# A change to a kernel

A Trainium2 kernel in raw Bass. Each change is traced through the code before it is run; then its result is given, and at the end why.

## The inputs

From the reference program:

~~~python
D_MODEL = 1024
BATCH = 1
SEQ = 256
DEPTH = 2
N_MIXERS = 2
N_POOL_LAYERS = (DEPTH + 1) // 2
N_MOBA_LAYERS = DEPTH // 2
POOL_WINDOWS = (2, 4, 8, 16)
N_POOL_GROUPS = len(POOL_WINDOWS)
POOL_GROUP = D_MODEL // N_POOL_GROUPS
HEAD_DIM = 64
N_HEADS = D_MODEL // HEAD_DIM
MOBA_BLOCK = 256
MOBA_TOPK = 3
Q_CHUNK = 128
NUM_BUCKETS = 32
MAX_DISTANCE = 1024
D_FF = 4 * D_MODEL
EPS = 1e-6
DEPTH_2 = 1
N_META = 16
GDN_HEADS = D_MODEL // 256
GDN_DK = 128
GDN_DV = 128
FOX_HEADS = D_MODEL // 128
FOX_DH = 64
D_MIX = GDN_HEADS * GDN_DV + FOX_HEADS * FOX_DH
CONV_K = 4
CHUNK = 64
BLOCK_Q = 128
D_FF_2 = -(-8 * D_MODEL // (3 * 256)) * 256
MASK_VALUE = -1e30
GDN_QKV = 2 * GDN_HEADS * GDN_DK + GDN_HEADS * GDN_DV
IN_SIZES = (GDN_HEADS * GDN_DK, GDN_HEADS * GDN_DK, GDN_HEADS * GDN_DV, GDN_HEADS * GDN_DV,
            GDN_HEADS, GDN_HEADS,
            FOX_HEADS * FOX_DH, FOX_HEADS * FOX_DH, FOX_HEADS * FOX_DH, FOX_HEADS)
D_IN = sum(IN_SIZES)
def setup_inputs(seed=0):
    out = dict(first_inputs(seed))
    for name, value in second_inputs(seed + 1).items():
        if name != "x":
            out[name + "_2"] = value
    return out
def setup_inputs(seed=0):
    import zlib
    import numpy as np
    out = dict(_drawn_inputs(seed))
    spreads = {}
    factors = {'norm_mix': 6.763,
     'norm_mlp': 3.533,
     'pool_scale': 3.283,
     'attn_norm_w_2': 3.532,
     'gdn_norm_w_2': 22.208,
     'ffn_norm_w_2': 12.621,
     'final_norm_w_2': 23.117,
     'fgate_b_2': 2.99}
    for name, (base, spread) in spreads.items():
        noise = np.random.default_rng([zlib.crc32(name.encode()), seed]).standard_normal(out[name].shape)
        drawn = base * np.exp(spread * noise) if base else spread * noise
        out[name] = __import__('jax').numpy.asarray(drawn.astype(out[name].dtype))
    for name, factor in factors.items():
        out[name] = (out[name] * factor).astype(out[name].dtype)
    return out
~~~

## The kernel

This version passes the check below. Parts that the changes do not touch are left out, as marked.

~~~python
# ... lines 1 to 3 stand in the diff
import concourse.bass as bass
from concourse import mybir
F32 = mybir.dt.float32
F32R = mybir.dt.float32r
ALU = mybir.AluOpType
ACT = mybir.ActivationFunctionType
AX_X = mybir.AxisListType.X
P = 128
SEQ = 256
NM = SEQ // P
D = 1024
KD = D // P
META = 16
TT = META + SEQ
EPS = 1e-6
NEG = -1e30
R = 4
SLOT = 4096
HALF = SLOT // 2
# ... lines 23 to 25 left out
HEADS, DH = 16, 64
BUCKETS = 32
FH = 8
GH = 4
# ... lines 30 to 36 left out
N_WIN, T_WIN = 73, 41
N_WOUT, T_WOUT = 80, 48
N_FFN, T_FFN = 82, 50
PASSES = [(0, 0), (0, 1), (1, 0)]
def slot_of(n):
    return {40: 2, 42: 0, 44: 2}.get(n, n % R)
def landed(n):
    s = slot_of(n)
    return s, 16 * len([i for i in range(n + 1) if slot_of(i) == s])
def build(nc, a, out):
    ctx = ExitStack()
    with ctx:
# ... lines 49 to 52 left out
        raw = sb("raw", [P, R, SLOT])
        w_at = nc.sbuf_base
        wh = sb("wh", [P, 2, HALF], F32R)
        wl = sb("wl", [P, 2, HALF], F32R)
        x = sb("x", [P, NM, D])
        f_at = nc.sbuf_base
        hf = sb("hf", [P, KD, TT])
        H = sb("H", [P, KD, TT], F32R)
        L = sb("L", [P, KD, TT], F32R)
        gate = [sb(f"gate{i}", [P, D]) for i in range(2)]
        ident = sb("ident", [P, P])
# ... lines 64 to 86 left out
        stat = sb("stat", [P, 8, 4])
# ... lines 88 to 90 left out
        rsum = sb("rsum", [P, 32])
        rrec = sb("rrec", [P, 32])
# ... lines 93 to 95 left out
        def at(name, off_k, shape, dt=F32):
            n = int(np.prod(shape[1:]))
            w0 = int(off_k * 256)
            v = arena[0:shape[0], w0:w0 + n]
            if dt is not F32:
                v = v.bitcast(dt)
            if len(shape) == 3:
                v = v.rearrange("p (a b) -> p a b", a=shape[1])
            if len(shape) == 4:
                v = v.rearrange("p (a b c) -> p a b c", a=shape[1], b=shape[2])
            return v
        def fixed(base, name, off_k, shape):
            return nc.alloc_sbuf_tensor_at(name, shape, F32, offset=base + int(off_k * 1024))
        tok = at("tok", 0, [P, NM, D])
# ... lines 110 to 129 left out
        tokm = at("tokm", 32, [META, D])
        gT = at("gT", 8, [P, 12, TT + 3])
        yT = at("yT", 21.5, [P, 12, TT])
        fT = at("fT", 34.5, [P, 12, TT])
        zs = at("zs", 47.5, [P, NM, 512])
        masks = gate[0][:, :].rearrange("p (l c) -> p l c", l=8)
        ncT = at("ncT", 58, [FH, TT])
# ... lines 137 to 156 stand in the diff
        T_ = fixed(w_at, "T_", 12, [P, NM, GH, P])
        EGb = fixed(w_at, "EGb", 16, [P, NM, GH, P])
        R1m = fixed(w_at, "R1m", 24, [META, GH, P])
        Kdm = fixed(w_at, "Kdm", 26, [META, GH, P])
        qsq = fixed(w_at, "qsq", 28, [P, NM, GH, P])
        DL = at("DL", 0, [P, NM, GH, P])
        E_ = at("E_", 4, [P, NM, GH, P])
# ... lines 164 to 173 left out
        ps = ctx.enter_context(nc.psum_tensor("ps", [P, 8, 512], F32))
# ... lines 175 to 178 left out
        NAMES = """x_in c_in cc_set mod_accb mod_accu pg_set par_in rb_in oh_in f_out tb_in made ptr pcopied c_e c_s
            cpad_z cpad_set mod_rd mod_chain mod_acc mod_mm mod_col split_h split_l split_used
            gate_diag gate_mm gate_set gate_out gate_in mods_set f_mm f_sb
            sq_done rstd_done xn_done tr_done hf_done hs_h hs_l sc_chain
            pool_chain  res_mul res_add res_add1  y_done
            r_done a_done th_done tl_done
# ... lines 185 to 191 stand in the diff
        S = {n: sem(n) for n in NAMES.split()}
        wmod = [a["w_mod"][l].rearrange("(k p) n -> p k n", p=P) for l in range(2)]
        wup = [a["w_up"][l].rearrange("(k p) n -> p k n", p=P) for l in range(2)]
# ... lines 195 to 203 left out
        WIN_COLS = [0, 512, 1024, 1536, 2056, 2568, 3080]
# ... lines 205 to 212 left out
        def count(lv, g):
            return sum(len(groups(i)) for i in range(1, lv)) + g
        block = ctx.enter_context(nc.Block())
        @block.sync
        def _(e):
# ... lines 218 to 271 left out
            for i in range(2, 7):
                free_split(T_QKV + (3 if i == 5 else i - 4))
                src = wqkv[:, :, 512 * i:512 * i + 512] if i < 6 else wo[:, :, 0:512]
# ... lines 275 to 302 left out
            for i in range(9):
# ... lines 304 to 309 left out
                src = win_w[:, :, WIN_COLS[i]:WIN_COLS[i] + 512] if i < 7 else wout[:, :, 512 * (i - 7):512 * (i - 6)]
# ... lines 311 to 342 left out
        def _(e):
# ... lines 344 to 347 left out
            e.affine_select(out=ident[:, :], in_=ident[:, :], compare_op=ALU.not_equal, fill=1.0, base=0,
                            pattern=[[-1, P]], channel_multiplier=1).then_inc(S["made"], 1)
# ... lines 350 to 363 left out
            e.affine_select(out=wtri[:, :], in_=wtri[:, :], compare_op=ALU.is_ge, fill=0.0, base=-(META + P),
                            pattern=[[1, META + P + TT]], channel_multiplier=-1).then_inc(S["made2"], 1)
# ... lines 366 to 418 left out
            e.affine_select(out=masks[:, 7, :], in_=masks[:, 7, :], compare_op=ALU.is_gt, fill=0.0, base=0,
                            pattern=[[-1, P]], channel_multiplier=1).then_inc(S["made2"], 1)
            e.wait_ge(S["made2"], 9)
            def bc(col, n, w):
                return col.unsqueeze(2).broadcast_to([n, GH, w])
# ... lines 424 to 428 left out
            e.tensor_tensor(DLm[0:META], masks[0:META, 7, 0:META].unsqueeze(1).broadcast_to([META, GH, META]),
                            bc(gdec[0:META, 0, :], META, META), ALU.mult).then_inc(S["dl_p"], 1)
            e.wait_ge(S["nc_set"], 1)
            e.dma_start(forget_rows.rearrange("(h t) -> h t", h=FH), ncT).then_inc(S["nc_out"], 16)
# ... lines 433 to 436 left out
            for i in range(2):
                hs = slice(4 * i, 4 * i + 4)
                e.affine_select(out=cm0[:, hs, :], in_=cm1[:, hs, 0:META + P], compare_op=ALU.is_ge, fill=NEG, base=META,
                                pattern=[[0, 4], [-1, META + P]], channel_multiplier=1).then_inc(S["cm_set"], 1)
# ... lines 441 to 446 stand in the diff
            for m in range(NM):
                e.wait_ge(S["at_d"], 2 + m)
                e.tensor_tensor(Al[:, m], AT[:, m], ident[:, :].unsqueeze(1).broadcast_to([P, GH, P]),
# ... lines 450 to 452 left out
            for m in range(NM):
                e.tensor_tensor(AT[:, m], AT[:, m], bc(f[:, 1 + m, :], P, P), ALU.mult).then_inc(S["at_f"], 1)
            e.tensor_tensor(ATm[0:META], ATm[0:META], bc(f[0:META, 0, :], META, META), ALU.mult).then_inc(S["at_f"], 1)
            def level_mask(lv, g):
                if g < 2:
                    e.tensor_tensor(Al[:, g], AT[:, g], masks[:, lv, :].unsqueeze(1).broadcast_to([P, GH, P]),
                                    ALU.mult).then_inc(S["al_p"], 1)
                else:
                    e.tensor_tensor(Alm[0:META], ATm[0:META], masks[0:META, lv, 0:META].unsqueeze(1)
                                    .broadcast_to([META, GH, META]), ALU.mult).then_inc(S["al_p"], 1)
# ... lines 463 to 465 left out
                level_mask(0, g)
            e.wait_ge(S["silu_set"], 4)
# ... lines 468 to 479 stand in the diff
                    e.wait_ge(S["gt_d"], 2)
                    e.wait_ge(S["f_set"], 4)
                    e.wait_ge(S["rinv_set"], 1)
                    for m in range(NM):
                        e.tensor_tensor(R1[:, m], v_t[:, m], bc(nrm[:, 1, 1, 1 + m, :], P, P), ALU.mult).then_inc(S["sc_p"], 1)
                if lv == 2:
                    e.tensor_tensor(R1m[:, :, :], kv_m[:, 1], bc(nrm[0:META, 1, 1, 0, :], META, P), ALU.mult).then_inc(S["sc_p"], 1)
                    e.tensor_tensor(Kdm[:, :, :], kv_m[:, 0], bc(coef[0:META, 2, 0, :], META, P), ALU.mult).then_inc(S["sc_p"], 1)
                if lv in (3, 4):
                    m = lv - 3
                    e.tensor_tensor(R2[:, m], k_t[:, m], bc(EG[:, 1 + m, 0:4], P, P), ALU.mult).then_inc(S["sc_p"], 1)
                    e.tensor_tensor(Kd[:, m], k_t[:, m], bc(coef[:, 2, 1 + m, :], P, P), ALU.mult).then_inc(S["sc_p"], 1)
                if lv == 5:
                    for m in range(NM):
                        qT_m = yT[:, 0:GH, META + P * m:META + P * m + P]
                        e.tensor_tensor(qsq[:, m], qT_m, qT_m, ALU.mult).then_inc(S["qg_p"], 1)
                    e.wait_ge(S["eg_set"], 2)
                    for m in range(NM):
                        e.tensor_tensor(QgT[:, m], yT[:, 0:GH, META + P * m:META + P * m + P], EGb[:, m], ALU.mult
                                        ).then_inc(S["qg_p"], 1)
            for lv in range(1, 7):
                for g in groups(lv):
                    if lv > 1:
                        e.wait_ge(S["x_mm"], count(lv - 1, g) + 1)
# ... lines 504 to 509 stand in the diff
            e.wait_ge(S["cc_set"], 1)
# ... lines 511 to 523 stand in the diff
                        src = raw[:, slot, 0:words].rearrange("p (k n) -> p k n", n=512)[
                            :, 4 * (q % 2):4 * (q % 2) + 4, 256 * hb:256 * hb + 256]
# ... lines 526 to 532 stand in the diff
            nfm = [0]
            def stats(res, ready=None):
                for m in range(NM):
# ... lines 536 to 548 left out
            def to_hf(scale=None, shift=None):
                i = nfm[0]
                nfm[0] += 1
                for k in range(KD):
                    e.wait_ge(S["tr_done"], 4 * i + k // 2 + 1)
                    src = ps[:, 4 + k // 2, (k % 2) * SEQ:(k % 2 + 1) * SEQ]
                    if scale is None:
                        ins = e.activation(hf[:, k, META:TT], src, ACT.Copy)
                    elif shift is None:
                        ins = e.activation(hf[:, k, META:TT], src, ACT.Copy, scale=scale[:, k:k + 1])
                    else:
                        ins = e.activation(hf[:, k, META:TT], src, ACT.Identity,
                                           scale=scale[:, k:k + 1], bias=shift(k))
                    ins.then_inc(S["hf_done"], 1)
# ... lines 563 to 635 left out
            for h in range(HEADS):
                for m in range(NM):
                    c0, w = ((256, 128), (0, 256))[m]
# ... lines 639 to 641 left out
                    e.activation(P_sc[:, h % 2, c0:c0 + w], t_sc[:, h % 4, c0:c0 + w], ACT.Exp, scale=-1.0,
                                 bias=stat[:, 4 + m, h % 4:h % 4 + 1],
                                 accum_out=rsum[:, (h // 4) * 8 + m * 4 + h % 4:(h // 4) * 8 + m * 4 + h % 4 + 1]
# ... lines 645 to 667 left out
            e.activation(stat[0:META, 1, NM:NM + 1], stat[0:META, 0, NM:NM + 1], ACT.Sqrt, scale=1.0 / D,
                         bias=epsc[0:META, :]).then_inc(S["sqm_done"], 1)
# ... lines 670 to 733 left out
            for h in range(FH + 1):
                if h < FH:
                    for m in range(NM):
                        c0, w = ((TT, META + P), (0, TT))[m]
                        e.wait_ge(S["ft_set"], 2 * h + m + 1)
# ... lines 739 to 754 stand in the diff
            def hv(b, n=P, w=P):
                return ps[0:n, b, 0:GH * w].rearrange("p (h c) -> p h c", h=GH)
            for g in range(3):
                e.wait_ge(S["t0_mm"], g + 1)
                if g < 2:
                    e.activation(T_[:, g], hv(4 + g), ACT.Copy).then_inc(S["t0_ev"], 1)
                else:
                    e.activation(Tm[0:META], hv(6, META, META), ACT.Copy).then_inc(S["t0_ev"], 1)
            for i, (dst, src) in enumerate([(v_t[:, 0], hv(7)), (v_t[:, 1], hv(4)),
                                            (kv_m[:, 0], hv(5, META)), (kv_m[:, 1], hv(6, META))]):
                e.wait_ge(S["gt_mm"], 3 + i)
                e.activation(dst, src, ACT.Copy).then_inc(S["gt_a"], 1)
            for lv in range(1, 7):
                for g in groups(lv):
                    e.wait_ge(S["x_mm"], count(lv, g) + 1)
                    if g < 2:
# ... lines 771 to 779 stand in the diff
                    e.activation(junk_o[:, 4 * m + h, :], ps[:, m, P * h:P * h + P], ACT.Square,
                                 accum_out=onrm[:, 0, m, h:h + 1]).then_inc(S["on_sq"], 1)
                e.wait_ge(S["on_sq"], 5 * m + 4)
# ... lines 783 to 792 stand in the diff
            split(T_FFN, N_FFN % R, before(N_FFN) + 32, cols=True, qs=(2, 3))
            def g_silu(j, t):
                e.wait_ge(S["split_used"], 2 * t + 1)
# ... lines 796 to 798 left out
            def g_aTh(j, buf):
                e.wait_ge(S["ga_done"], j + 1)
                e.activation(aTh[buf][:, 0:2, :], act[:, 0:2, :], ACT.Copy).then_inc(S["gth_done"], 1)
# ... lines 802 to 827 left out
        def _(e):
# ... lines 829 to 862 left out
            def mod_halves(j, r, ks):
                base = nch[0] + 14 * (j - 2)
# ... lines 865 to 924 left out
            def rstd(m):
# ... lines 926 to 928 left out
                e.reciprocal(stat[:, 2, m:m + 1], stat[:, 1, m:m + 1]).then_inc(S["rstd_done"], 1)
                e.wait_ge(S["rstd_done"], i + 1)
            def normalise_tile(m):
                rstd(m)
                e.tensor_scalar(tok[:, m, :], x[:, m, :], stat[:, 2, m:m + 1], None, ALU.mult).then_inc(S["xn_done"], 1)
            def normalise():
# ... lines 935 to 954 stand in the diff
                            :, 4 * (q % 2):4 * (q % 2) + 4, 256 * hb:256 * hb + 256]
# ... lines 956 to 962 stand in the diff
            def residual(g, made, done, b=0, then=None):
                i = nr[0]
                nr[0] += 1
                e.wait_ge(*made)
                def gated(m, c):
                    e.wait_ge(*done[2 * m + c])
                    e.tensor_tensor(tok[:, m, 512 * c:512 * c + 512], ps[:, b + 2 * m + c, :],
                                    gate[g][:, 512 * c:512 * c + 512], ALU.mult).then_inc(S["res_mul"], 1)
                def add(c):
# ... lines 972 to 996 left out
            src = hf
            for lv in range(4):
# ... lines 999 to 1004 left out
                src = dst
# ... lines 1006 to 1028 left out
            used, y = S["split_used"], S["y_done"]
# ... lines 1030 to 1094 left out
            def scores(h):
                for m in range(NM):
                    c0, w = ((256, 128), (0, 256))[m]
# ... lines 1098 to 1100 left out
                    e.tensor_tensor_reduce(out=t_sc[:, h % 4, c0:c0 + w], in0=ps[:, 4 + h % 4, c0:c0 + w],
                                           in1=backwards(TB[:, h, 0:w]), scale=-float(DH) ** -0.5, scalar=3e38,
                                           op0=ALU.add, op1=ALU.min,
                                           accum_out=stat[:, 4 + m, h % 4:h % 4 + 1]).then_inc(S["t_set"], 1)
# ... lines 1105 to 1220 left out
            def bc(col, n, w):
                return col.unsqueeze(2).broadcast_to([n, GH, w])
# ... lines 1223 to 1230 left out
                    e.tensor_tensor(dst[:, m], hv(b + m), E_[:, m], ALU.mult).then_inc(S["at_d"], 1)
            def key_factors():
                for s in range(3):
                    n, src = (META, dgm[0:META]) if s == 0 else (P, Al[:, s - 1])
# ... lines 1235 to 1245 left out
            def first_inverse():
                for g in range(3):
                    e.wait_ge(S["al_p"], g + 1)
                    if g < 2:
                        e.tensor_tensor(TT_[:, g], ident[:, :].unsqueeze(1).broadcast_to([P, GH, P]), Al[:, g],
                                        ALU.subtract).then_inc(S["t0_set"], 1)
                    else:
# ... lines 1253 to 1265 stand in the diff
                    for m in range(NM):
                        c0, w = ((TT, META + P), (0, TT))[m]
                        if h >= 2:
                            e.wait_ge(S["fp_set"], 2 * (h - 2) + m + 1)
                        e.tensor_tensor_reduce(out=t_f[:, h % 2, c0:c0 + w], in0=ps[:, 4 + h % 2, c0:c0 + w],
                                               in1=(cm0, cm1)[m][:, h, :], scale=-float(DH) ** -0.5, scalar=3e38,
                                               op0=ALU.add, op1=ALU.min,
                                               accum_out=stat[:, 4 + m, h % 2:h % 2 + 1]).then_inc(S["ft_set"], 1)
                if h == 0:
# ... lines 1275 to 1298 stand in the diff
                        last = e.tensor_tensor(TT_[:, g], TT_[:, g], hv(6 + g), ALU.subtract)
                        if lv < 6:
                            last = e.tensor_tensor(T_[:, g], T_[:, g], hv(3 + g), ALU.subtract)
                    else:
                        e.tensor_tensor(TTm[0:META], TTm[0:META],
                                        ps[0:META, 5, 64:128].rearrange("p (h c) -> p h c", h=GH), ALU.subtract)
                        last = e.tensor_tensor(Tm[0:META], Tm[0:META], hv(5, META, META), ALU.subtract)
                    last.then_inc(S["t_up"], 1)
# ... lines 1307 to 1312 stand in the diff
            def out_bias(m):
                e.wait_ge(S["on_sq"], 5 * m + 4)
                e.scalar_tensor_tensor(out=onrm[:, 1, m, :], in0=onrm[:, 0, m, :], scalar=1.0 / P, in1=coef[:, 3, 1 + m, :],
                                       op0=ALU.mult, op1=ALU.add).then_inc(S["ob_set"], 1)
            e.wait_ge(S["q_set"], 1)
            e.wait_ge(S["s1_mm"], 1)
            e.tensor_copy(Sst, hv(5)).then_inc(S["s_set"], 1)
            for m in range(NM):
                e.wait_ge(S["ws_mm"], m + 1)
# ... lines 1322 to 1327 stand in the diff
                        e.scalar_tensor_tensor(out=Sst[:, h, :], in0=Sst[:, h, :], scalar=EG[:, 1, 8 + h:9 + h],
                                               in1=ps[:, 7, P * h:P * h + P], op0=ALU.mult, op1=ALU.add
                                               ).then_inc(S["s_set"], 1)
                    out_bias(0)
            e.wait_ge(S["oz_set"], 2)
            for m in range(NM):
# ... lines 1334 to 1336 left out
                e.reciprocal(onrm[:, 2, m, :], onrm[:, 0, m, :]).then_inc(S["on_set"], 1)
                e.wait_ge(S["on_set"], m + 1)
                v = tok[:, m, 0:512]
                e.tensor_tensor(v.rearrange("p (h d) -> p h d", h=GH), hv(m), bc(onrm[:, 2, m, :], P, P), ALU.mult
                                ).then_inc(S["og_set"], 1)
# ... lines 1342 to 1358 stand in the diff
            def g_mul(j, t):
                e.wait_ge(S["gr_done"], j + 1)
                e.wait_ge(S["split_used"], 2 * t + 2)
# ... lines 1362 to 1395 left out
        def _(e):
# ... lines 1397 to 1430 left out
            def feature_major(ready, free=()):
                for s, v in free:
                    e.wait_ge(s, v)
                for m in range(NM):
                    e.wait_ge(*ready[m])
                    for k in range(KD):
                        ins = e.transpose(ps[:, 4 + k // 2, (k % 2) * SEQ + P * m:(k % 2) * SEQ + P * m + P],
                                          tok[:, m, P * k:P * k + P], ident[:, :])
                        if m == 1 and k % 2:
                            ins.then_inc(S["tr_done"], 1)
            def xn_ready():
                i = nx[0]
                nx[0] += 1
                return [(S["xn_done"], 2 * i + 1), (S["xn_done"], 2 * i + 2)]
            ng = [0]
            fresh = [None]
# ... lines 1447 to 1451 left out
            def rows_half(hb, b, name, src=(H, L)):
                w = [q[:, hb, :].rearrange("p (k n) -> p k n", k=4) for q in (wh, wl)]
                for m in range(NM):
                    bank = b(m) if callable(b) else b + m
# ... lines 1456 to 1464 left out
            def wo_out(t):
                for hb in range(2):
                    half(t, hb)
                    rows_half(hb, lambda m: 2 * m, "y_done").then_inc(S["split_used"], 1)
                for m in range(NM):
                    for hb in range(2):
                        w = [q[:, hb, :].rearrange("p (k n) -> p k n", k=4) for q in (wh, wl)]
                        if m == 0:
                            half(t + 1, hb)
                        for k in range(4):
                            for n, (xa, wb) in enumerate(PASSES):
                                ins = e.matmul(ps[:, 2 * m + 1, :], (H, L)[xa][:, 4 * hb + k, META + P * m:META + P * m + P],
                                               w[wb][:, k, :], start=(hb == 0 and k == 0 and n == 0),
                                               stop=(hb == 1 and k == 3 and n == 2))
                        if m == 1:
                            ins.then_inc(S["split_used"], 1)
                        elif hb == 1:
                            ins.then_inc(S["y_done"], 1)
# ... lines 1483 to 1491 left out
            def half(t, hb):
                e.wait_ge(S["split_l"], 4 * t + 2 * hb + 2)
# ... lines 1494 to 1542 left out
            def open_y(*ready):
                e.wait_ge(*ready)
                for b in range(4):
                    e.matmul(ps[:, b, :], zrow[:, :], zrow[:, 0:1].broadcast_to([1, 512]), start=True, stop=False)
# ... lines 1547 to 1790 left out
            def fox_scores(h):
# ... lines 1792 to 1801 left out
                ins.then_inc(S["fs_mm"], 2)
            e.wait_ge(S["pj_ev"], 26)
            fox_scores(0)
            for m in range(NM):
                for h in range(GH):
                    ins = e.matmul(ps[:, 6 + m, P * h:P * h + P], gdec[:, 1 + m, h:h + 1].broadcast_to([P, P]), tri,
                                   start=True, stop=True)
                ins.then_inc(S["eg_mm"], 1)
# ... lines 1810 to 1816 stand in the diff
                ins.then_inc(S["vt_mm"], 1)
            for h in range(FH + 2):
                if h % 2 == 0 and 2 <= h < FH:
                    fox_scores(h)
                g = h - 1
                if 0 <= g < FH:
                    e.wait_ge(S["fp_set"], 2 * g + 2)
                    if g == 0:
# ... lines 1825 to 1850 stand in the diff
                    if g < 2:
                        ins = e.transpose(ps[:, 4 + g, P * h:P * h + P], TT_[:, g, h, :], ident[:, :])
                    else:
                        ins = e.transpose(ps[0:META, 6, META * h:META * h + META], TTm[0:META, h, :], ident[0:META, 0:META])
                ins.then_inc(S["t0_mm"], 1)
            def token_major(i, b, blk, t0, w):
                for h in range(GH):
                    ins = e.transpose(ps[0:w, b, P * h:P * h + P], yT[:, blk + h, t0:t0 + w], ident[:, :])
                ins.then_inc(S["gt_mm"], 1)
            token_major(0, 2, GH, META, P)
# ... lines 1861 to 1867 stand in the diff
                    e.wait_ge(*((S["t0_ev"], g + 1) if lv == 1 else (S["t_up"], count(lv - 1, g) + 1)))
                    if lv > 1:
                        e.wait_ge(S["x_ev"], count(lv - 1, g) + 1)
# ... lines 1871 to 1905 left out
            e.wait_ge(S["t_up"], count(7, 0))
            e.wait_ge(S["sc_p"], 8)
            for h in range(GH):
                ins = e.matmul(ps[0:META, 4, P * h:P * h + P], TTm[0:META, h, :], R1m[:, h, :], start=True, stop=True)
            ins.then_inc(S["uw_mm"], 1)
            for m in range(NM):
                for h in range(GH):
                    ins = e.matmul(ps[:, m, P * h:P * h + P], TT_[:, m, h, :], R1[:, m, h, :], start=True, stop=True)
                ins.then_inc(S["uw_mm"], 1)
            for m in range(NM):
# ... lines 1916 to 1931 stand in the diff
                    e.matmul(ps[:, m, P * h:P * h + P], QgT[:, m, h, :], Sst[:, h, :], start=True, stop=False)
                    ins = e.matmul(ps[:, m, P * h:P * h + P], PT[:, m, h, :], vn[:, h, :], start=False, stop=True)
                ins.then_inc(S["go_mm"], 1)
                if m == 0:
# ... lines 1936 to 1944 stand in the diff
            def g_up(j, t):
                first = isinstance(j, int) and j == 0
                feature_rows(t, None if first else (S["ga_done"], j))
# ... lines 1948 to 1981 left out
def distance_rows():
    d = np.arange(NDIST) - (P - 1)
    half, far = BUCKETS // 2, 1024
# ... lines 1985 to 1992 left out
    for lv in range(7):
# ... lines 1994 to 2012 left out
~~~

## The check

Each version is built for the chip and then run in the instruction-level simulator with its race detector on. The run must end, and the outputs must be finite and agree with the reference within bounds. A version can fail by a data race, a semaphore race, a deadlock, NaN or inf, wrong values, a read of memory that it has not written, or a refusal by the build. The simulator fills memory that was never written with NaN and refuses most reads of bytes that still belong to an earlier tile.

## Change 1, to the kernel above

~~~diff
--- before.py
+++ after.py
@@ -1,3 +1,4 @@
+import itertools
 import math
 from contextlib import ExitStack
 import numpy as np
@@ -137,20 +138,21 @@
         cm0 = at("cm0", 8, [P, FH, META + P])
         cm1 = at("cm1", 12.75, [P, FH, TT])
         cm1_rows = at("cm1_rows", 12.75, [P, FH * TT])
-        vt = fixed(f_at, "vt", 0, [P, NM, 512])
-        vtm = fixed(f_at, "vtm", 4, [META, 512])
-        t_f = fixed(f_at, "t_f", 6, [P, 2, 416])
-        P_f = fixed(f_at, "P_f", 9.5, [P, 2, 416])
-        PTa = at("PTa", 52, [P, 2, 384])
-        PTb = at("PTb", 55.5, [META, 2, 256])
-        rf = rsum
-        k_t = fixed(f_at, "k_t", 4, [P, NM, GH, P])
+        vx = fixed(f_at, "vx", 8.25, [P, 2, FH // 2, 192])
+        vxm = fixed(w_at, "vxm", 20, [META, FH // 2, 192])
+        frec = fixed(w_at, "frec", 23, [P, SEQ])
+        t_f = fixed(f_at, "t_f", 0, [P, 2, 416])
+        P_f = fixed(f_at, "P_f", 20, [P, 2, 528])
+        PTx = at("PTx", 52, [P, 2, 416])
+        PTm = at("PTm", 55.5, [META, 2, 32])
+        foT = at("foT", 43, [P, FH // 2, SEQ])
+        k_t = fixed(f_at, "k_t", 20, [P, NM, GH, P])
         v_t = fixed(f_at, "v_t", 8, [P, NM, GH, P])
         kv_m = fixed(f_at, "kv_m", 12, [META, 2, GH, P])
         AT = fixed(f_at, "AT", 16, [P, NM, GH, P])
-        PT = fixed(f_at, "PT", 20, [P, NM, GH, P])
+        PT = fixed(f_at, "PT", 4.25, [P, NM, GH, P])
         u = fixed(f_at, "u", 8, [P, NM, GH, P])
-        wT = fixed(f_at, "wT", 12, [P, NM, GH, P])
+        wT = fixed(f_at, "wT", 17, [P, NM, GH, P])
         Al = fixed(w_at, "Al", 0, [P, NM, GH, P])
         X = fixed(w_at, "X", 4, [P, NM, GH, P])
         TT_ = fixed(w_at, "TT_", 8, [P, NM, GH, P])
@@ -185,7 +187,7 @@
             qkv_mm ev_act ev_dve s_mm t_set p_set pt_mm pt_ev o_mm o_ev rec_set out_st
             row_in xm_in sqm_done par2_in wsm_in mask_in made2 xp_done xnm_done mtr_done hfm_done
             sm_mm sm_set pj_mm pj_ev cv_ev vtm_ev on_sq ob_set conv silu_set tk_d tk_a nc_mm nc_set nc_out gs_mm gs_set cm_in cm_set
-            vt_mm vt_ev og_set fs_mm ft_set fp_set fpt_mm fpa_ev fpb_ev fo_mm fo_ev
+            vt_mm vt_ev vx_set og_set fs_mm ft_set fp_set fpt_mm fpa_ev fpb_ev fo_mm fo_ev
             gt_mm gt_d gt_a dg_p kn_set f_set rinv_set sc_p dl_p d_mm e_set eg_mm eg_set qg_p q_mm q_set kk_mm at_d at_f at_p
             t0_set t0_mm t0_ev al_p x_mm x_ev z_mm t_up uw_mm u_ev w_ev s1_mm ws_mm vn_set go_mm ds_mm s_set
             on_set oz_set r2_add gr_done ga_done gth_done gtl_done fin_set"""
@@ -441,6 +443,10 @@
                 e.wait_ge(S["cm_set"], 2 * i + 1)
                 e.affine_select(out=cm1[:, hs, :], in_=cm1[:, hs, :], compare_op=ALU.is_ge, fill=NEG, base=META + P,
                                 pattern=[[0, 4], [-1, TT]], channel_multiplier=1).then_inc(S["cm_set"], 1)
+            e.wait_ge(S["split_used"], 2 * T_WIN + 14)
+            e.memset(vx[:, :, :, 64:128], 1.0).then_inc(S["vx_set"], 1)
+            e.memset(vxm[:, :, 64:128], 1.0).then_inc(S["vx_set"], 1)
+            e.memset(P_f[:, :, 416:528], 0.0).then_inc(S["vx_set"], 1)
             e.wait_ge(S["at_d"], 1)
             e.tensor_tensor(dgm[0:META], ATm[0:META], ident[0:META, 0:META].unsqueeze(1).broadcast_to([META, GH, META]),
                             ALU.mult).then_inc(S["dg_p"], 1)
@@ -468,12 +474,13 @@
             for m in range(NM):
                 e.tensor_tensor(zs[:, m, :].rearrange("p (h d) -> p h d", h=GH), zs[:, m, :].rearrange("p (h d) -> p h d", h=GH),
                                 gnorm[:, :].unsqueeze(1).broadcast_to([P, GH, P]), ALU.mult).then_inc(S["oz_set"], 1)
-            for m in range(NM):
-                e.wait_ge(S["at_d"], 4 + m)
-                e.affine_select(out=PT[:, m], in_=PT[:, m], compare_op=ALU.is_ge, fill=0.0, base=0,
-                                pattern=[[0, GH], [1, P]], channel_multiplier=-1).then_inc(S["at_p"], 1)
-                e.wait_ge(S["at_p"], 2 * m + 1)
-                e.tensor_tensor(PT[:, m], PT[:, m], bc(f[:, 1 + m, :], P, P), ALU.mult).then_inc(S["at_p"], 1)
+            def query_products():
+                for m in range(NM):
+                    e.wait_ge(S["at_d"], 4 + m)
+                    e.affine_select(out=PT[:, m], in_=PT[:, m], compare_op=ALU.is_ge, fill=0.0, base=0,
+                                    pattern=[[0, GH], [1, P]], channel_multiplier=-1).then_inc(S["at_p"], 1)
+                    e.wait_ge(S["at_p"], 2 * m + 1)
+                    e.tensor_tensor(PT[:, m], PT[:, m], bc(f[:, 1 + m, :], P, P), ALU.mult).then_inc(S["at_p"], 1)
             def right_sides(lv):
                 if lv == 1:
                     e.wait_ge(S["gt_a"], 4)
@@ -504,6 +511,8 @@
                     else:
                         e.wait_ge(S["t0_set"], g + 1)
                     level_mask(lv, g)
+                if lv == 1:
+                    query_products()
                 right_sides(lv)
         @block.scalar
         def _(e):
@@ -511,13 +520,13 @@
             e.activation(ccol[:, 1, :], ccol[:, 4, :], ACT.Exp, scale=-1.0).then_inc(S["c_e"], 1)
             e.wait_ge(S["f_mm"], 1)
             e.activation(ftab[:, :], ps[0:HEADS, 6, 0:NDIST], ACT.Copy, scale=float(DH) ** 0.5).then_inc(S["f_sb"], 1)
-            def split(t, slot, land, cols=False, words=SLOT, qs=range(4)):
+            def split(t, slot, land, cols=False, words=SLOT, qs=range(4), swap=False):
                 e.wait_ge(raw_in[slot], land)
                 pw = words // 4
                 for q in qs:
                     hb = q // 2
                     if q % 2 == 0:
-                        halves_done = 2 * t + hb - 1
+                        halves_done = 2 * t + hb - 1 + (swap and t == T_WOUT + 1 and hb)
                         if not (isinstance(t, int) and halves_done <= 0):
                             e.wait_ge(S["split_used"], halves_done)
                     if cols:
@@ -526,7 +535,8 @@
                         dst = wh[:, hb, 0:words // 2].rearrange("p (k n) -> p k n", n=256)[
                             :, 4 * (q % 2):4 * (q % 2) + 4, :]
                     else:
-                        src = raw[:, slot, q * pw:(q + 1) * pw]
+                        r = (q + 2) % 4 if swap else q
+                        src = raw[:, slot, r * pw:(r + 1) * pw]
                         dst = wh[:, hb, (q % 2) * pw:(q % 2 + 1) * pw]
                     e.activation(dst, src, ACT.Copy).then_inc(S["split_h"], 1)
             nnorm = [0]
@@ -739,16 +749,16 @@
                         if h >= 2 and m == 0:
                             e.wait_ge(S["fpt_mm"], h - 1)
                         e.activation(P_f[:, h % 2, c0:c0 + w], t_f[:, h % 2, c0:c0 + w], ACT.Exp, scale=-1.0,
-                                     bias=stat[:, 4 + m, h % 2:h % 2 + 1],
-                                     accum_out=rf[:, FH * m + h:FH * m + h + 1]).then_inc(S["fp_set"], 1)
+                                     bias=stat[:, 4 + m, h % 2:h % 2 + 1]).then_inc(S["fp_set"], 1)
                 if h == 0:
                     e.wait_ge(S["vt_mm"], 3)
-                    e.activation(vtm[:, :], ps[0:META, 0, :], ACT.Copy).then_inc(S["vtm_ev"], 1)
+                    e.activation(vxm.rearrange("p c (j d) -> p c j d", j=3)[:, :, 0:3:2, :],
+                                 ps[0:META, 0, :].rearrange("p (c j d) -> p c j d", c=4, j=2), ACT.Copy).then_inc(S["vtm_ev"], 1)
                 if h >= 1:
                     e.wait_ge(S["fpt_mm"], h)
                     if h >= 3:
                         e.wait_ge(S["fo_mm"], h - 2)
-                    e.activation(PTb[:, (h - 1) % 2, :], ps[0:META, 6 + (h - 1) % 2, 0:256], ACT.Copy
+                    e.activation(PTm[:, (h - 1) % 2, :], ps[0:META, 6 + (h - 1) % 2, 0:32], ACT.Copy
                                  ).then_inc(S["fpb_ev"], 1)
             e.wait_ge(S["kn_set"], 3)
             e.activation(nrm[:, 1, 1], nrm[:, 0, 1], ACT.Sqrt, bias=epsc[:, :]).then_inc(S["rinv_set"], 1)
@@ -771,9 +781,13 @@
                         e.activation(X[:, g], hv(g), ACT.Copy).then_inc(S["x_ev"], 1)
                     else:
                         e.activation(Xm[0:META], hv(2, META, META), ACT.Copy).then_inc(S["x_ev"], 1)
+            e.wait_ge(S["z_mm"], count(7, 0))
+            split(T_WOUT, *landed(N_WOUT), qs=(0, 1), swap=True)
             for i, (dst, src) in enumerate([(um[:, :, :], hv(4, META)), (u[:, 0], hv(0)), (u[:, 1], hv(1))]):
                 e.wait_ge(S["uw_mm"], i + 1)
                 e.activation(dst, src, ACT.Copy).then_inc(S["u_ev"], 1)
+            e.wait_ge(S["uw_mm"], 5)
+            split(T_WOUT, *landed(N_WOUT), qs=(2, 3), swap=True)
             for m in range(NM):
                 e.wait_ge(S["go_mm"], m + 1)
                 for h in range(GH):
@@ -783,10 +797,14 @@
                 e.wait_ge(S["ob_set"], m + 1)
                 e.activation(onrm[:, 0, m, :], onrm[:, 1, m, :], ACT.Sqrt).then_inc(S["on_sq"], 1)
                 if m == 0:
-                    e.wait_ge(S["s1_mm"], 1)
-                    split(T_WOUT, *landed(N_WOUT))
-            to_hf()
-            split(T_WOUT + 1, *landed(N_WOUT + 1))
+                    split(T_WOUT + 1, *landed(N_WOUT + 1), qs=(0, 1), swap=True)
+            otr = 4 * nfm[0]
+            nfm[0] += 1
+            for b in range(2):
+                e.wait_ge(S["tr_done"], otr + 1 + 3 * b)
+                e.activation(H[:, 2 * b:2 * b + 2, META:TT], ps[:, 4 + b, :].rearrange("p (k t) -> p k t", k=2), ACT.Copy
+                             ).then_inc(S["hs_h"], 1)
+            split(T_WOUT + 1, *landed(N_WOUT + 1), qs=(2, 3), swap=True)
             stats(0, [(S["r2_add"], 2), (S["r2_add"], 4)])
             split(T_FFN, N_FFN % R, before(N_FFN) + 32, cols=True, qs=(0, 1))
             to_hf(pcol[:, 1, 24:32])
@@ -935,20 +953,22 @@
                 for m in range(NM):
                     normalise_tile(m)
             nhf = [0]
+            direct = [0]
             def split_h(c0=META):
                 i = nhf[0]
                 nhf[0] += 1
                 for b in range(4):
-                    e.wait_ge(S["hf_done"], 8 * i + 2 * b + 2)
+                    e.wait_ge(S["hf_done"], 8 * (i - direct[0]) + 2 * b + 2)
                     s = slice(2 * b, 2 * b + 2)
                     e.tensor_copy(H[:, s, c0:TT], hf[:, s, c0:TT]).then_inc(S["hs_h"], 1)
                     e.wait_ge(S["hs_h"], 4 * i + b + 1)
                     e.tensor_tensor(L[:, s, c0:TT], hf[:, s, c0:TT], H[:, s, c0:TT].bitcast(F32), ALU.subtract
                                     ).then_inc(S["hs_l"], 1)
-            def split(t, slot, cols=False, words=SLOT, qs=range(4)):
+            def split(t, slot, cols=False, words=SLOT, qs=range(4), swap=False):
                 pw = words // 4
                 for q in qs:
                     e.wait_ge(S["split_h"], 4 * t + q + 1)
+                    r = (q + 2) % 4 if swap else q
                     hb = q // 2
                     if cols:
                         src = raw[:, slot, 0:words].rearrange("p (k n) -> p k n", n=512)[
@@ -956,7 +976,7 @@
                         o, i1 = (w[:, hb, 0:words // 2].rearrange("p (k n) -> p k n", n=256)[
                             :, 4 * (q % 2):4 * (q % 2) + 4, :] for w in (wl, wh))
                     else:
-                        src = raw[:, slot, q * pw:(q + 1) * pw]
+                        src = raw[:, slot, r * pw:(r + 1) * pw]
                         o, i1 = (w[:, hb, (q % 2) * pw:(q % 2 + 1) * pw] for w in (wl, wh))
                     e.tensor_tensor(o, src, i1.bitcast(F32), ALU.subtract).then_inc(S["split_l"], 1)
             nr = [0]
@@ -1253,13 +1273,13 @@
                         e.tensor_tensor(TTm[0:META], ident[0:META, 0:META].unsqueeze(1).broadcast_to([META, GH, META]),
                                         Alm[0:META], ALU.subtract).then_inc(S["t0_set"], 1)
             decayed(AT, 0)
-            for h in range(FH + 2):
+            for h in range(FH + 3):
                 g = h - 2
-                if g >= 0:
+                if 0 <= g < FH:
                     e.wait_ge(S["fpt_mm"], g + 1)
                     if g >= 2:
                         e.wait_ge(S["fo_mm"], g - 1)
-                    e.tensor_copy(PTa[:, g % 2, :], ps[:, 2 + g % 2, 0:384]).then_inc(S["fpa_ev"], 1)
+                    e.tensor_copy(PTx[:, g % 2, :], ps[:, 2 + g % 2, 0:416]).then_inc(S["fpa_ev"], 1)
                 if h < FH:
                     e.wait_ge(S["fs_mm"], h + 1)
                     e.wait_ge(S["cm_set"], 2 if h < 4 else 4)
@@ -1275,24 +1295,43 @@
                     decayed(PT, 2)
                     for m in range(NM):
                         e.wait_ge(S["vt_mm"], m + 1)
-                        e.tensor_copy(vt[:, m, :], ps[:, 6 + m, :]).then_inc(S["vt_ev"], 1)
-                if h == 2:
+                        e.tensor_copy(vx[:, m].rearrange("p c (j d) -> p c j d", j=3)[:, :, 0:3:2, :],
+                                      ps[:, 6 + m, :].rearrange("p (c j d) -> p c j d", c=4, j=2)).then_inc(S["vt_ev"], 1)
+                if h == 1:
                     key_factors()
-                if h == 7:
+                if h == 4:
                     first_inverse()
-            e.wait_ge(S["fp_set"], 2 * FH)
-            e.reciprocal(rrec[:, 0:2 * FH], rf[:, 0:2 * FH]).then_inc(S["rec_set"], 1)
-            e.wait_ge(S["rec_set"], 5)
-            e.wait_ge(S["fo_mm"], FH)
-            for m in range(NM):
-                e.tensor_tensor(tok[:, m, 512:1024].rearrange("p (h d) -> p h d", h=FH),
-                                ps[:, m, :].rearrange("p (h d) -> p h d", h=FH),
-                                rrec[:, FH * m:FH * m + FH].unsqueeze(2).broadcast_to([P, FH, DH]), ALU.mult
-                                ).then_inc(S["fo_ev"], 1)
+                g = h - 3
+                if g >= 0:
+                    lo, hi = (slice(0, DH), slice(DH, P)) if g % 2 == 0 else (slice(DH, P), slice(0, DH))
+                    e.wait_ge(S["fo_mm"], g + 1)
+                    e.reciprocal(frec[lo, :], ps[hi, g % 2, 0:SEQ]).then_inc(S["rec_set"], 1)
+                    e.wait_ge(S["rec_set"], 5 + g)
+                    e.tensor_tensor(foT[lo, g // 2, :], ps[lo, g % 2, 0:SEQ], frec[lo, :], ALU.mult).then_inc(S["fo_ev"], 1)
+            oh0 = 4 * nhf[0]
+            nhf[0] += 1
+            direct[0] = 1
+            def forget_halves():
+                e.wait_ge(S["sc_p"], 8)
+                e.wait_ge(S["al_p"], 3 + count(6, 1) + 1)
+                e.wait_ge(S["fo_ev"], FH)
+                for b in range(2):
+                    s, v = slice(4 + 2 * b, 6 + 2 * b), foT[:, 2 * b:2 * b + 2, :]
+                    e.tensor_copy(H[:, s, META:TT], v).then_inc(S["hs_h"], 1)
+                    e.wait_ge(S["hs_h"], oh0 + b + 1)
+                    e.tensor_tensor(L[:, s, META:TT], v, H[:, s, META:TT].bitcast(F32), ALU.subtract).then_inc(S["hs_l"], 1)
+            def delta_low():
+                for b in range(2):
+                    s = slice(2 * b, 2 * b + 2)
+                    e.wait_ge(S["hs_h"], oh0 + 3 + b)
+                    e.tensor_tensor(L[:, s, META:TT], ps[:, 4 + b, :].rearrange("p (k t) -> p k t", k=2),
+                                    H[:, s, META:TT].bitcast(F32), ALU.subtract).then_inc(S["hs_l"], 1)
             for m in range(NM):
                 e.wait_ge(S["gt_mm"], m + 1)
                 e.tensor_copy(k_t[:, m], hv(2 + m)).then_inc(S["gt_d"], 1)
             for lv in range(1, 7):
+                if lv == 6:
+                    forget_halves()
                 for g in groups(lv):
                     e.wait_ge(S["z_mm"], count(lv, g) + 1)
                     if g < 2:
@@ -1307,6 +1346,8 @@
             e.wait_ge(S["q_mm"], 1)
             e.tensor_scalar(coef[:, 3, 1:3, :], ps[:, 3, 0:8].rearrange("p (m h) -> p m h", m=NM), EPS, EPS * P,
                             ALU.add, ALU.mult).then_inc(S["q_set"], 1)
+            e.wait_ge(S["qg_p"], 4)
+            split(T_WOUT, landed(N_WOUT)[0], qs=(0, 1), swap=True)
             for m in range(NM):
                 e.wait_ge(S["uw_mm"], 4 + m)
                 e.tensor_copy(wT[:, m], hv(2 + m)).then_inc(S["w_ev"], 1)
@@ -1322,6 +1363,7 @@
                 e.wait_ge(S["u_ev"], m + 2)
                 e.tensor_tensor(vn, u[:, m], hv(6), ALU.subtract).then_inc(S["vn_set"], 1)
                 if m == 0:
+                    split(T_WOUT, landed(N_WOUT)[0], qs=(2, 3), swap=True)
                     e.wait_ge(S["ds_mm"], 1)
                     e.wait_ge(S["s_set"], 1)
                     for h in range(GH):
@@ -1342,17 +1384,18 @@
                 e.wait_ge(S["og_set"], 2 * m + 1)
                 e.tensor_tensor(v, v, zs[:, m, :], ALU.mult).then_inc(S["og_set"], 1)
                 if m == 0:
-                    split(T_WOUT, landed(N_WOUT)[0])
-            def residual2(i, done, then):
+                    split(T_WOUT + 1, landed(N_WOUT + 1)[0], qs=(0, 1), swap=True)
+            def residual2(i, done, then, bank=lambda m, c: 2 * m + c):
                 for m in range(NM):
                     for c in range(2):
                         e.wait_ge(*done[2 * m + c])
                         xc = x[:, m, 512 * c:512 * c + 512]
-                        e.tensor_tensor(xc, xc, ps[:, 2 * m + c, :], ALU.add).then_inc(S["r2_add"], 1)
+                        e.tensor_tensor(xc, xc, ps[:, bank(m, c), :], ALU.add).then_inc(S["r2_add"], 1)
                     then(m)
-            split_h()
-            split(T_WOUT + 1, landed(N_WOUT + 1)[0])
-            residual2(0, [(y, 11), (y, 12), (used, 2 * T_WOUT + 2), (used, 2 * T_WOUT + 4)], normalise_tile)
+            delta_low()
+            split(T_WOUT + 1, landed(N_WOUT + 1)[0], qs=(2, 3), swap=True)
+            residual2(0, [(y, 11), (y, 12), (used, 2 * T_WOUT + 3), (used, 2 * T_WOUT + 4)], normalise_tile,
+                      lambda m, c: 2 + m + 4 * c)
             split(T_FFN, N_FFN % R, cols=True, qs=(0, 1))
             split_h()
             split(T_FFN, N_FFN % R, cols=True, qs=(2, 3))
@@ -1810,7 +1853,7 @@
             e.wait_ge(S["e_set"], 3)
             e.wait_ge(S["silu_set"], 2)
             key_products(2, 0)
-            for i, (b, t0, w) in enumerate(((6, META, P), (7, META + P, P), (0, 0, META))):
+            for i, (b, t0, w) in enumerate(((6, 0, P), (7, P, P), (0, 2 * P, META))):
                 e.wait_ge(*((S["eg_set"], i + 1) if i < 2 else (S["at_d"], 2)))
                 for c in range(4):
                     ins = e.transpose(ps[0:w, b, P * c:P * c + P], fT[:, 8 + c, t0:t0 + w], ident[:, :])
@@ -1825,26 +1868,29 @@
                         e.wait_ge(S["at_d"], 5)
                         e.wait_ge(S["vt_ev"], 2)
                         e.wait_ge(S["vtm_ev"], 1)
+                        e.wait_ge(S["vx_set"], 3)
                     if g >= 2:
                         e.wait_ge(S["fpa_ev"], g - 1)
                         e.wait_ge(S["fpb_ev"], g - 1)
                     Pg = P_f[:, g % 2, :]
-                    for c, c0 in enumerate((META, META + P, TT + META)):
-                        e.transpose(ps[:, 2 + g % 2, P * c:P * c + P], Pg[:, c0:c0 + P], ident[:, :])
-                    for c, c0 in enumerate((0, TT)):
-                        ins = e.transpose(ps[0:META, 6 + g % 2, P * c:P * c + P], Pg[:, c0:c0 + META], ident[:, :])
-                    ins.then_inc(S["fpt_mm"], 1)
+                    pt = ps[:, 2 + g % 2, :]
+                    e.transpose(pt[:, 0:P], Pg[:, TT:TT + P], ident[:, :])
+                    e.transpose(pt[:, P:2 * P], Pg[:, 0:P], ident[:, :])
+                    e.transpose(pt[:, 288:416], Pg[:, P:2 * P], ident[:, :])
+                    e.matmul(pt[:, 256:288], Pg[:, TT + P:TT + 2 * P], ident[:, 96:128], start=True, stop=True)
+                    e.matmul(ps[0:META, 6 + g % 2, 0:32], Pg[:, 2 * P:TT], ident[:, 96:128], start=True, stop=True
+                             ).then_inc(S["fpt_mm"], 1)
                 g = h - 2
                 if g >= 0:
                     e.wait_ge(S["fpa_ev"], g + 1)
                     e.wait_ge(S["fpb_ev"], g + 1)
-                    c = slice(DH * g, DH * g + DH)
-                    a_, b_ = PTa[:, g % 2, :], PTb[:, g % 2, :]
-                    e.matmul(ps[:, 0, c], b_[:, P:2 * P], vtm[:, c], start=True, stop=False)
-                    e.matmul(ps[:, 0, c], a_[:, 2 * P:3 * P], vt[:, 0, c], start=False, stop=True)
-                    e.matmul(ps[:, 1, c], b_[:, 0:P], vtm[:, c], start=True, stop=False)
-                    e.matmul(ps[:, 1, c], a_[:, 0:P], vt[:, 0, c], start=False, stop=False)
-                    e.matmul(ps[:, 1, c], a_[:, P:2 * P], vt[:, 1, c], start=False, stop=True).then_inc(S["fo_mm"], 1)
+                    if g >= 2:
+                        e.wait_ge(S["fo_ev"], g - 1)
+                    c = slice(DH * (g % 2), DH * (g % 2) + P)
+                    o, a_, b_ = ps[:, g % 2, :], PTx[:, g % 2, :], PTm[:, g % 2, :]
+                    e.matmul(o[:, 0:SEQ], vx[:, 0, g // 2, c], a_[:, 0:SEQ], start=True, stop=False)
+                    e.matmul(o[:, 96:SEQ], vx[:, 1, g // 2, c], a_[:, SEQ:416], start=False, stop=False)
+                    e.matmul(o[:, 224:SEQ], vxm[:, g // 2, c], b_, start=False, stop=True).then_inc(S["fo_mm"], 1)
             for g in range(3):
                 e.wait_ge(S["t0_set"], g + 1)
                 for h in range(GH):
@@ -1861,7 +1907,7 @@
             token_major(1, 3, GH, META + P, P)
             e.wait_ge(S["silu_set"], 3)
             token_major(2, 7, 2 * GH, META, P)
-            e.wait_ge(S["fo_ev"], 2)
+            e.wait_ge(S["fo_ev"], FH)
             for lv in range(1, 7):
                 for g in groups(lv):
                     e.wait_ge(S["al_p"], 3 + count(lv, g) + 1)
@@ -1916,16 +1962,30 @@
                 for h in range(GH):
                     ins = e.matmul(ps[:, 2 + m, P * h:P * h + P], R2[:, m, h, :], TT_[:, m, h, :], start=True, stop=True)
                 ins.then_inc(S["uw_mm"], 1)
+            whalf = [[q[:, hb, :].rearrange("p (k n) -> p k n", k=4) for q in (wh, wl)] for hb in range(2)]
+            def out_steps(c, m):
+                for k in range(4):
+                    for n, (xa, wb) in enumerate(PASSES):
+                        yield e.matmul(ps[:, 2 + m + 4 * c, :], (H, L)[xa][:, 4 + k, META + P * m:META + P * m + P],
+                                       whalf[0][wb][:, k, :], start=(k == 0 and n == 0), stop=False)
+            early = itertools.chain(out_steps(0, 0), out_steps(0, 1))
+            def fill(n):
+                for _ in range(n):
+                    next(early)
             e.wait_ge(S["u_ev"], 1)
             for h in range(GH):
                 ins = e.matmul(ps[:, 5, P * h:P * h + P], Kdm[:, h, :], um[:, h, :], start=True, stop=True)
             ins.then_inc(S["s1_mm"], 1)
+            e.wait_ge(S["w_ev"], 2)
+            e.wait_ge(S["hs_l"], 26)
+            half(T_WOUT, 0)
             for m in range(NM):
+                fill((3, 5)[m])
                 e.wait_ge(S["s_set"], 1 + 4 * m)
-                e.wait_ge(S["w_ev"], m + 1)
                 for h in range(GH):
                     ins = e.matmul(ps[:, 6, P * h:P * h + P], wT[:, m, h, :], Sst[:, h, :], start=True, stop=True)
                 ins.then_inc(S["ws_mm"], 1)
+                fill(3)
                 e.wait_ge(S["vn_set"], m + 1)
                 e.wait_ge(S["at_p"], 4)
                 for h in range(GH):
@@ -1936,9 +1996,35 @@
                     for h in range(GH):
                         ins = e.matmul(ps[:, 7, P * h:P * h + P], Kd[:, m, h, :], vn[:, h, :], start=True, stop=True)
                     ins.then_inc(S["ds_mm"], 1)
-            feature_major([(S["og_set"], 2), (S["og_set"], 4)])
-            fresh[0] = 24
-            wo_out(T_WOUT)
+            for ins in early:
+                pass
+            ins.then_inc(S["split_used"], 1)
+            e.wait_ge(S["s_set"], 5)
+            half(T_WOUT + 1, 0)
+            for m in range(NM):
+                for ins in out_steps(1, m):
+                    pass
+            ins.then_inc(S["split_used"], 1)
+            for m in range(NM):
+                e.wait_ge(S["og_set"], 2 * m + 2)
+                for k in range(4):
+                    ins = e.transpose(ps[:, 4 + k // 2, (k % 2) * SEQ + P * m:(k % 2) * SEQ + P * m + P],
+                                      tok[:, m, P * k:P * k + P], ident[:, :])
+                    if m == 1 and k % 2:
+                        ins.then_inc(S["tr_done"], k)
+            for c in range(2):
+                for m in range(NM):
+                    half(T_WOUT + c, 1)
+                    for k in range(4):
+                        if c == 0:
+                            e.wait_ge(S["hs_l"], 27 + k // 2)
+                        for n, (xa, wb) in enumerate(PASSES):
+                            ins = e.matmul(ps[:, 2 + m + 4 * c, :], (H, L)[xa][:, k, META + P * m:META + P * m + P],
+                                           whalf[1][wb][:, k, :], start=False, stop=(k == 3 and n == 2))
+                    ins.then_inc(S["y_done" if m == 0 else "split_used"], 1)
+            feature_major(xn_ready())
+            open_y(S["r2_add"], 4)
+            fresh[0] = 28
             feature_major(xn_ready())
             open_y(S["r2_add"], 4)
             fresh[0] = 28
~~~

### Trace

1. Hunks in order.
- `import itertools` is added.
- Names: `vx`, `vxm`, `frec`, `PTx`, `PTm`, `foT` are new. `t_f`, `P_f`, `k_t`, `PT`, `wT` move.
- `vx_set` is added.
- Pool engine: three memsets. `query_products()` moves behind level 1.
- Scalar: `split` gains `swap`. The fox evacuations change. The `T_WOUT` splits are cut in halves. `H` slices 0:4 are written straight from banks 4, 5.
- Vector: `split` gains `swap`. `foT` comes from `frec`. `forget_halves` and `delta_low` are added. `residual2` takes a bank function giving 2, 3, 6, 7.
- PE: the fox products are transposed (banks 0 to 3, 6, 7). Output matmuls go early into banks 2, 3, 6, 7. `feature_major([...og_set...])` and `wo_out` go, and `feature_major(xn_ready())`, `open_y`, `fresh[0] = 28` now stand twice.

2. Layout from `f_at` in KiB: `hf` 0 to 8.5, `H` 8.5 to 17, `L` 17 to 25.5. `t_f` is 0 to 3.25, `PT` 4.25 to 8.25, `vx` 8.25 to 14.25, `AT` 16 to 20, `P_f` 20 to 24.125, `k_t` 20 to 24, `wT` 17 to 21. `vx` meets `v_t` and `kv_m`, which scalar writes after `gt_mm` 3. PE issues that after the fox matmuls. `k_t` replaces `P_f` after `gt_mm` 1, also later in PE order, and the Trainium skill says that matmuls complete in program order. These overlaps close.

3. Does the zero fill cover what PE reads? Tile 0 of `P_f` holds columns 272:416, and the memset covers 416:528. The read `Pg[:, TT + P:TT + 2 * P]` is 400:528, waiting on `vx_set` 3. Tile 0 has 16 real keys there, visible only to queries from 112, and `ident[:, 96:128]` picks queries 96 to 127. The tail keys of tile 1, 256:272, are likewise visible only to its queries from 112, and land in `o[:, 224:SEQ]`, 32 columns matching `PTm`. `o[:, 96:SEQ]` is 160 columns, matching `a_[:, 256:416]`. The ones in `vx` columns 64:128 give the sums in the other 64 partitions. For odd g the slice is 64:192, giving ones first and values second, and `lo`/`hi` swap accordingly. Closed.

4. Is bank g % 2 reused too soon? For g = 2 PE waits `fo_ev` 1, for g = 7 it waits `fo_ev` 6. `vtm_ev` 1 protects bank 0 before g = 0. Vector does `foT` for g at h = g + 3, after copying `PTx` for h - 2, so `fo_mm` can proceed. The last trip, h = 10, has g = 7 and no copy. Closed.

5. `forget_halves` writes `H` 12.75 to 17 and `L` 21.25 to 25.5. These cover part of `kv_m`, part of `AT`, and part of `k_t`. The `sc_p` sequence is 2 (R1), 4 (R1m, Kdm), 8 (R2, Kd), so `sc_p` 8 covers the readers of `kv_m` and `k_t`. `al_p` at level 6, group 1 covers the last full `AT` read. That mask is issued after `x_mm` of level 5, which does not need level 6 of vector. No cycle.

6. Weight buffers. `wh` half 0 is `w_at` 0 to 8, over `Al` and `X`; scalar waits `z_mm` `count(7, 0)`. `wh` half 1 lies over `TT_` and `T_`; scalar waits `uw_mm` 5. `wl` half 0 lies at 16 to 24 over `EGb`, `vxm`, `frec`; vector waits `qg_p` 4 and has itself finished with `frec`. `wl` half 1 lies over `R1m`, `Kdm`, `qsq`; vector is past `s1_mm`, `q_mm`. Closed.

7. `split_used`, with T = T_WOUT. PE raises 2T+1 after the early stream, 2T+2 after the second stream, 2T+3 after c = 0, m = 1, and 2T+4 after c = 1, m = 1. Scalar waits 2(T+1)-1 = 2T+1 for half 0 of the next tile, and with `swap` 2T+3 for half 1. Both are the true last readers. The early stream has 24 matmuls; the fills take 3+3+5+3 = 14 and the rest drain in `for ins in early`. `w_ev` 2 frees banks 2, 3; `vn_set` 2 and `s_set` 5 free banks 6, 7. `tr_done` rises by 1 and then 3, matching `otr + 1` and `otr + 4`. Closed.

8. Residual. Vector waits (y, 11), (y, 12), (used, 2T+3), (used, 2T+4) and reads bank `2 + m + 4 * c`. The order is bank 2, bank 6, `normalise_tile(0)`, bank 3, bank 7, `normalise_tile(1)`. All four sums are finished by those waits.

9. What does PE do next? `feature_major(xn_ready())` has an empty `free`. For m = 0 it waits only `xn_done` 2i+1 and then transposes into `ps[:, 4 + k // 2, (k % 2) * SEQ + ...]`. k = 6 and k = 7 write bank 7, columns 0:128 and 256:384, on all partitions. Vector reads all 512 columns of bank 7 in the m = 1, c = 1 add. Does anything order the two? `xn_done` 2i+1 comes from `normalise_tile(0)`, which vector issues before both m = 1 adds. PE's only wait on `r2_add` 4 is in `open_y`, after all transposes. The omitted `rstd` lines cannot make vector's own later add precede an increment it issued earlier. In the removed form the residual read banks 0 to 3, which these transposes never touch.

10. The suspicion holds: bank 7 is written by TensorE while VectorE may still be reading it. The Trainium skill's PSUM page says that a TensorE write and a VectorE read in one bank and quadrant at once raise a collision, and that the two must be guarded by semaphore. If the transpose lands first, the residual also adds wrong data. Bank 6 is safe, since its m = 0 read precedes `xn_done` 2i+1.

11. The duplicate. The second `feature_major(xn_ready())` takes i+1 and waits `xn_done` 2i+3. After residual 0 vector has made only two more increments, 2i+1 and 2i+2. The next normalisation, if any, would follow the feed-forward, whose `g_up` matmuls PE issues behind this wait. Vector's `g_mul` waits on `split_used` values from those matmuls. This is a hang on the printed lines, reached only after the first `feature_major` and its `open_y`.

12. Ranking. The unordered bank 7 pair comes in the first `feature_major`, before PE reaches the second. It is unordered on every schedule, and the race detector should meet it before execution stalls. The duplicated call is the second fault and would show as a hang if the race were not reported. The forecast is a data race on PSUM bank 7, with deadlock as the alternative.

Verdict before the run: it fails with a data race (chance of passing: 2 in 100).

### Result

The version failed with a data race.

~~~text
RaceCondition: Single-core race (core 0)
WRITE(v_t_60) without proper synchronization with prior op WRITE(PT_63) which is Pool instruction #106, but this WRITE is only synchronized with Pool instructions through #97.
Prior Instruction I-588 :  PL TensorTensor wait:S[at_p]>=3 out=[dt.float32@PT_63_set+512:[[1024, 128], [1, 512]]] in=[dt.float32@PT_63_set+512:[[1024, 128], [1, 512]], dt.float32@coef_set+8:[[48, 128], [1, 4], [0, 128]]] op=AluOpType.mult  update:S[at_p]++1
[cut]
~~~

## Trying a fix

The cut message names a write to `v_t` that is unordered against Pool #106, the `at_p`>=3 multiply of `PT[:, 1]`. The WRITE is synchronized only through #97. `PT` now starts at 4.25 KiB and takes 4 KiB, so it ends at 8.25, while `v_t` and `u` start at 8. The last 64 words of `PT[:, 1]` are the first 64 of `v_t[:, 0]`. A wait on `at_p` would not suffice: `u` lands there before the last `PT` matmul reads. `PT` must end by 8; `t_f` ends at 3.25, so 4 fits. Steps 9 to 11 hold too: `xn_done` lets PE overwrite bank 7 before the last residual read, and the second `feature_major` waits for increments nobody makes. One copy must go, and the other must wait for `r2_add` 4.

~~~diff
--- before.py
+++ after.py
@@ -151,5 +151,5 @@
         kv_m = fixed(f_at, "kv_m", 12, [META, 2, GH, P])
         AT = fixed(f_at, "AT", 16, [P, NM, GH, P])
-        PT = fixed(f_at, "PT", 4.25, [P, NM, GH, P])
+        PT = fixed(f_at, "PT", 4, [P, NM, GH, P])
         u = fixed(f_at, "u", 8, [P, NM, GH, P])
         wT = fixed(f_at, "wT", 17, [P, NM, GH, P])
@@ -2023,8 +2023,5 @@
                                            whalf[1][wb][:, k, :], start=False, stop=(k == 3 and n == 2))
                     ins.then_inc(S["y_done" if m == 0 else "split_used"], 1)
-            feature_major(xn_ready())
-            open_y(S["r2_add"], 4)
-            fresh[0] = 28
-            feature_major(xn_ready())
+            feature_major(xn_ready(), [(S["r2_add"], 4)])
             open_y(S["r2_add"], 4)
             fresh[0] = 28
~~~

`PT` then holds 4 to 8 KiB, clear of `t_f`, `vx`, `v_t` and `u`. The residual needs only sums that PE has already issued, so waiting for `r2_add` 4 before the transposes makes no cycle, and it orders all reads of banks 6 and 7. One `xn_ready` matches the two normalisations. The main risks are a tensor placed in the left-out layout lines over 4 to 4.25 KiB, and another unordered pair that the first race hid. Chance of passing: 80 in 100.

The patched version passed the check.

The run confirms that the patched version passes (it was not run on a chip). The new address cures the overlap, for `v_t` and for `u`. The `r2_add` wait orders bank 7 but also holds the m = 0 transposes into banks 4 to 6, giving up their overlap with the m = 1 adds. No run tested the `feature_major` hunk alone. That nobody makes the awaited increments partly rests on left-out lines.

## Why change 1 failed

The rule, from the message, is that two writes to the same bytes need an ordering; that the bytes are the same comes from the code. In the earlier passing kernel `PT` stood at 20 to 24 KiB, clear of `v_t` and `u`. A chip would be harmed too (not run): even in a lucky order `v_t` and then `u` spoil a corner of `PT` before PE reads it for `go_mm`.

The trace in hindsight. The outcome was forecast rightly, but by a wrong cause: steps 9 and 10 decided it with bank 7. Step 2 misses the fault: "These overlaps close" holds for the pairs that it names but not for the layout, since it printed `PT` as 4.25 to 8.25 and never set it against `v_t`, 8 to 12. Step 12 is false at "The forecast is a data race on PSUM bank 7": another pair was reported. Steps 9 and 10 hold on the printed lines as a second fault, and step 11 likely as a third, but no run reported either. The patched version has neither: it makes one call, with `[(S["r2_add"], 4)]` before the transposes.

To carry over. When fixed-address buffers move, compare every moved range in bytes with each neighbour's range over both lifetimes, including quarter-KiB offsets; here a 4 KiB buffer at 4.25 runs into one that starts at 8.
